# A change to a kernel

A Trainium2 kernel in Tile. Each change is traced through the code before it is run; then its result is given, and at the end why.

## The inputs

From the reference program:

~~~python
D_MODEL = 2048
BATCH = 1
SEQ = 256
DEPTH = 1
N_MEM = 256
ATT_HEAD_DIM = 128
ATT_WIDTH = D_MODEL // 2
ATT_HEADS = ATT_WIDTH // ATT_HEAD_DIM
MOBA_BLOCK = 256
MOBA_TOPK = 3
Q_CHUNK = 64
SGU_WIDTH = D_MODEL // 2
SGU_CHUNK = 128
SGU_GROUP_DIM = 128
SGU_GROUPS = SGU_WIDTH // SGU_GROUP_DIM
MEM_HEADS = 4
MEM_WIDTH = D_MODEL // 2
MEM_HEAD_DIM = MEM_WIDTH // MEM_HEADS
N_BRANCH = 3
DN_ALPHA = (2 * DEPTH) ** 0.25
DN_BETA = (8 * DEPTH) ** -0.25
LN_EPS = 1e-5
IN_WIDTHS = (ATT_WIDTH, ATT_WIDTH, ATT_WIDTH, ATT_WIDTH,
             SGU_WIDTH, SGU_WIDTH, SGU_WIDTH,
             MEM_WIDTH, MEM_WIDTH,
             N_BRANCH * D_MODEL)
kernel_name = 'moba_gmlp_memxattn_gated_hybrid'
_first_inputs = setup_inputs
_narrow_inputs = setup_inputs
~~~

The reference program's inputs, by name, type and shape:

~~~text
x: float32 [1, 256, 2048]
mem: float32 [1, 256, 2048]
w_in: float32 [2048, 15360]
w_mem_k: float32 [2048, 1024]
w_mem_v: float32 [2048, 1024]
w_s: float32 [8, 128, 128]
b_s: float32 [8, 128]
ln_v_g: float32 [1024]
ln_v_b: float32 [1024]
w_branch_attn: float32 [1024, 2048]
w_branch_sgu: float32 [1024, 2048]
w_branch_mem: float32 [1024, 2048]
w_out: float32 [2048, 2048]
ln_g: float32 [2048]
ln_b: float32 [2048]
~~~

## The kernel

This version passes the check below.

~~~python
from contextlib import ExitStack
import concourse.bass as bass
import concourse.tile as tile
from concourse import mybir
from concourse.masks import make_identity
from concourse._compat import with_exitstack
F32 = mybir.dt.float32
F32R = mybir.dt.float32r
AF = mybir.ActivationFunctionType
ALU = mybir.AluOpType
AX = mybir.AxisListType
P = 128
D = 2048
S = 256
W = 1024
KT = D // P
NH = 8
MH = 4
ALPHA = 2.0 ** 0.25
EPS = 1e-5
MASKED = -3.0e38
@with_exitstack
def decoder_layer(ctx, tc, xT, memT, x_tok, w_st, w_mv, w_mk, w_zc, w_qc, w_za, w_qk, w_ug, w_zg,
                  w_br, w_o, w_sT, sgu_bc, ln_g, ln_b, out):
    nc = tc.nc
    const = ctx.enter_context(tc.tile_pool(name="const", bufs=1))
    big = ctx.enter_context(tc.tile_pool(name="big", bufs=1))
    wts = ctx.enter_context(tc.tile_pool(name="wts", bufs=1))
    work = ctx.enter_context(tc.tile_pool(name="work", bufs=2))
    dram = ctx.enter_context(tc.tile_pool(name="dram", bufs=1, space=bass.MemoryType.DRAM))
    psum = ctx.enter_context(tc.tile_pool(name="psum", bufs=1, space=bass.MemoryType.PSUM))
    def w1(name, shape=(P, S)):
        return work.tile(list(shape), F32, tag="w1", name=name, bufs=8)
    def w2(name, shape=(P, 512)):
        return work.tile(list(shape), F32, tag="w2", name=name, bufs=6)
    def snap(name, shape=(P, 512)):
        return work.tile(list(shape), F32, tag="snap", name=name, bufs=5)
    def spill(name, shape, dt=F32):
        return dram.tile(list(shape), dt, tag=name, name=name)
    def new_acc(name):
        return psum.tile([P, 512], F32, tag="acc", name=name, bufs=3)
    def new_sps(name):
        return psum.tile([P, 512], F32, tag="sps", name=name, bufs=3)
    def new_aux(name, shape):
        return psum.tile(list(shape), F32, tag="aux", name=name, bufs=2)
    def split(hi, lo, v):
        nc.scalar.activation(hi, v, AF.Copy)
        nc.vector.tensor_tensor(lo, v, hi.bitcast(F32), op=ALU.subtract)
    late, pending = [], []
    def step(run):
        old = late[:]
        del late[:]
        run()
        for fn in old:
            fn()
    def tick():
        for item in list(pending):
            item.pop(0)()
            if not item:
                pending.remove(item)
    def flush():
        while late:
            step(lambda: None)
        while pending:
            tick()
    chunks, held_at = [], {}
    raw, ready, act_raw = {}, [], {}
    ptr = {"load": 0, "half": 0}
    hold = {}
    loaded = {}
    riders = {}
    def load_chunk(i):
        if 0 < i < 20:
            with tc.issue_after(loaded[i - 1].ins):
                load_one(i)
        else:
            load_one(i)
        for fn in riders.pop(i, ()):
            with tc.issue_after(loaded[i].ins):
                fn()
    def load_one(i):
        if i % 3 == 2 and i < 16 or i >= OUT and (i - OUT) % 3 == 2:
            t = big.tile([P, 2, 1024], F32, tag="vg", name=f"raw{i}")
        else:
            t = wts.tile([P, 2, 1024], F32, tag="raw", name=f"raw{i}", bufs=2)
        raw[i] = t
        if i < 8:
            a = w2(f"mraw{i}", (P, 2, S))
            act_raw[i] = a
            if i == 0:
                for kk in range(2):
                    nc.sync.dma_start(a[:, kk], memT[:, kk])
                    for c in (slice(0, 512), slice(512, 1024)):
                        loaded[i] = nc.sync.dma_start(t[:, kk, c], chunks[i][:, kk, c])
                return
            nc.sync.dma_start(a, memT[:, 2 * i:2 * i + 2, :])
        for h in range(2) if i < 4 else (slice(0, 2),):
            loaded[i] = nc.sync.dma_start(t[:, h], chunks[i][:, h])
    def room_after(i):
        return i - 3 if i <= 16 or i >= OUT + 2 else i - 2
    def load_after(c):
        while ptr["load"] < len(chunks) and room_after(ptr["load"]) <= c:
            ptr["load"] += 1
            load_chunk(ptr["load"] - 1)
    def prep_half():
        i, h = divmod(ptr["half"], 2)
        ptr["half"] += 1
        if i in held_at:
            hi, lo = held_at[i](h)
            split(hi, lo, raw[i][:, h].rearrange("p (k c) -> p k c", c=S))
        else:
            hi = wts.tile([P, 1024], F32R, tag="hi", name=f"hi{i}_{h}", bufs=3)
            lo = wts.tile([P, 1024], F32R, tag="lo", name=f"lo{i}_{h}", bufs=3)
            n = 512 if i == 0 else 1024
            for c in range(0, 1024, n):
                split(hi[:, c:c + n], lo[:, c:c + n], raw[i][:, h, c:c + n])
            ready.append((hi, lo))
        if h == 1:
            del raw[i]
            load_after(i)
    def c_half(ahead=2):
        while len(ready) < ahead + 1 and ptr["half"] < 2 * len(chunks):
            prep_half()
        return ready.pop(0)
    for w in (w_mv, w_mk, w_zc, w_qc):
        chunks += [w[j] for j in range(8)]
    chunks += [w_za[j] for j in range(3)]
    chunks += [w_br[2 * 8 + j] for j in range(8)]
    chunks += [w_za[j] for j in range(3, 8)]
    chunks += [w_qk[j] for j in range(16)]
    chunks += [w_ug[j] for j in range(3)]
    chunks += [w_br[j] for j in range(8)]
    chunks += [w_ug[j] for j in range(3, 8)]
    chunks += [w_zg[j] for j in range(8)]
    chunks += [w_br[8 + j] for j in range(8)]
    def held(i, kh):
        def dst(h):
            k0 = 8 * kh + 4 * h
            if not hold:
                hold[0] = big.tile([P, KT, 2 * S], F32R, tag="hl", name="hold")
                hold[1] = [wts.tile([P, 4, 2 * S], F32R, tag=("rA", "rB")[q % 2], name=f"hold{q}",
                                    bufs=(2, 4)[q % 2]) for q in range(4)]
            t = hold[0][:, k0:k0 + 4] if i == 0 else hold[1][k0 // 4]
            return t[:, :, 0:S], t[:, :, S:2 * S]
        return dst
    OUT = len(chunks)
    for j in range(16):
        chunks.append(w_o[j])
        if j in (4, 7, 10, 13):
            held_at[len(chunks) - 1] = held(*divmod((4, 7, 10, 13).index(j), 2))
    chunks = [c.rearrange("p (h f) -> p h f", h=2) for c in chunks]
    def channels_mm(ps, x, hi, lo, first, last):
        nc.tensor.matmul(ps, hi, x, start=first, stop=False)
        return nc.tensor.matmul(ps[:, S:2 * S], lo, x[:, 0:S], start=False, stop=last)
    def channel_tile(xs, name, fin):
        ps = new_acc(name)
        for h in range(2):
            hi, lo = c_half()
            for k in range(8):
                c = slice(k * P, (k + 1) * P)
                channels_mm(ps, xs(8 * h + k), hi[:, c], lo[:, c], h == 0 and k == 0, h == 1 and k == 7)
            if h == 1:
                def done():
                    fin(ps)
                    tick()
                late.append(done)
            yield
    def joined(out_ap, ps, name):
        lo = w1(f"{name}l")
        nc.scalar.activation(lo, ps[:, S:2 * S], AF.Copy)
        nc.vector.tensor_tensor(out_ap, ps[:, 0:S], lo, op=ALU.add)
    def rstd_of(mv, n, name):
        v = work.tile([P, n], F32, tag="rs_v", name=f"{name}v")
        r = work.tile([P, n], F32, tag="rs_r", name=f"{name}r")
        t = work.tile([P, n], F32, tag="rs_t", name=f"{name}t")
        nc.vector.tensor_scalar(v, mv[:, :, 1], EPS, None, op0=ALU.add)
        nc.scalar.activation(r, v, AF.Sqrt)
        nc.vector.reciprocal(r, r)
        nc.vector.tensor_tensor(t, r, r, op=ALU.mult)
        nc.vector.tensor_tensor(t, t, v, op=ALU.mult)
        nc.vector.tensor_scalar(t, t, -0.5, 1.5, op0=ALU.mult, op1=ALU.add)
        nc.vector.tensor_tensor(r, r, t, op=ALU.mult)
        return r
    zero = const.tile([P, P], F32, name="zero")
    nc.vector.memset(zero, 0.0)
    warm = new_aux("warm", (P, P))
    for i in range(8):
        nc.tensor.matmul(warm, zero, zero, start=True, stop=True)
    ident = const.tile([P, P], F32, name="ident")
    make_identity(nc, ident)
    mask = const.tile([P, 384], F32, name="mask")
    nc.gpsimd.memset(mask, 0.0)
    for c0 in (0, 256):
        nc.gpsimd.affine_select(out=mask[:, c0:c0 + P], in_=mask[:, c0:c0 + P], compare_op=ALU.is_ge,
                                fill=MASKED, base=0, pattern=[[-1, P]], channel_multiplier=1)
    xhl = big.tile([P, KT, 2 * S], F32R, tag="hl", name="xhl")
    xT_v = xT.rearrange("p (f g k) s -> g p f k s", f=2, g=2)
    xhl_v = xhl.rearrange("p (f g k) s -> g p f k s", f=2, g=2)
    xf_d = {(f, g): spill(f"xf{f}_{g}", (P, 4, 2 * P)) for f in (1, 2, 3, 4) for g in range(2)}
    def x_stages():
        X, F = {}, {}
        def load(g):
            def go():
                X[g] = wts.tile([P, 2, 4, S], F32, tag="rB", name=f"X{g}", bufs=4)
                nc.sync.dma_start(X[g], xT_v[g])
            return go
        def parts(g, f):
            return lambda: split(xhl_v[g][:, f, :, 0:S], xhl_v[g][:, f, :, S:2 * S], X[g][:, f])
        def sums(g):
            def go():
                F[g] = [snap(f"F{g}{i}", (P, 4, P)) for i in range(4)]
                a11, a12 = (X[g][:, f, :, 0:P] for f in range(2))
                a21, a22 = (X[g][:, f, :, P:S] for f in range(2))
                s1, s2, s3, s4 = F[g]
                nc.vector.tensor_tensor(s1, a21, a22, op=ALU.add)
                nc.vector.tensor_tensor(s2, s1, a11, op=ALU.subtract)
                nc.vector.tensor_tensor(s3, a11, a21, op=ALU.subtract)
                nc.vector.tensor_tensor(s4, a12, s2, op=ALU.subtract)
            return go
        def sum_parts(g, i):
            def go():
                t = wts.tile([P, 4, 2 * P], F32R, tag="xsf", name=f"xw{g}{i}", bufs=3)
                split(t[:, :, 0:P], t[:, :, P:2 * P], F[g][i])
                late.append(lambda: nc.sync.dma_start(xf_d[i + 1, g], t.bitcast(F32)))
            return go
        return ([load(0), load(1)], [fn for g in range(2) for fn in
                                     [parts(g, 0), parts(g, 1), sums(g)] + [sum_parts(g, i) for i in range(4)]])
    x_loads, x_work = x_stages()
    UNITS = 8
    PRODUCTS = ("M1", "M5", "M6", "M3", "M7", "M4", "M2")
    FORM = {"M5": 1, "M6": 2, "M3": 4, "M7": 3}
    rt, shl, xsf, sp = {}, {}, {}, {}
    def s_load(u, blk, h):
        if u >= UNITS:
            return
        tag, bufs = ("rA", 2) if blk == 0 else ("rB", 4)
        t = wts.tile([P, 2048], F32, tag=tag, name=f"b{blk}_{u}_{h}", bufs=bufs)
        nc.sync.dma_start(t, w_st[u, blk, h])
        rt[u, blk, h] = t
    B11, B12, B22, B21 = range(4)
    def s_sum(s):
        u, r = divmod(s, 14)
        if u >= UNITS:
            return
        p, h = divmod(r, 2)
        other = {"M5": B12, "M6": B22, "M4": B21}.get(PRODUCTS[p])
        if other is not None:
            o = rt[u, B11, h]
            nc.vector.tensor_tensor(o, rt[u, other, h], o, op=ALU.subtract)
    def s_prep(s):
        u, r = divmod(s, 14)
        if u >= UNITS:
            return
        p, h = divmod(r, 2)
        p = PRODUCTS[p]
        if p in FORM:
            t = wts.tile([P, 4, 2 * P], F32R, tag="xsf", name=f"xf{s}", bufs=3)
            nc.sync.dma_start(t.bitcast(F32), xf_d[FORM[p], h])
            xsf[s] = t
        b = lambda blk: rt[u, blk, h]
        sub = lambda o, x, y: nc.vector.tensor_tensor(o, x, y, op=ALU.subtract)
        src = {"M1": B11, "M5": B11, "M6": B11, "M4": B11, "M3": B22, "M7": B12, "M2": B21}[p]
        hi = wts.tile([P, 2048], F32R, tag="shl", name=f"sh{s}", bufs=4)
        lo = wts.tile([P, 2048], F32R, tag="shl", name=f"sl{s}", bufs=4)
        split(hi, lo, b(src))
        shl[s] = (hi, lo)
        if p == "M3":
            sub(b(B12), b(B22), b(B12))
            s_load(u, B21, h)
        elif p == "M7":
            s_load(u + 1, B12, h)
        elif p == "M4":
            s_load(u + 1, B11, h)
        elif p == "M2":
            s_load(u + 1, B22, h)
    def s_stream(finish):
        bank, kept = {}, {}
        def keep(name, ps):
            kept[name] = snap(name)
            nc.scalar.activation(kept[name], ps, AF.Copy)
        def result(u, t, n, ps, name):
            r = kept[name]
            nc.vector.tensor_tensor(r, ps, r, op=ALU.add)
            finish(u, t, n, r)
        def evacuate(u, p):
            if p == "M1":
                keep(f"k1_{u}", bank["b"])
            elif p == "M5":
                keep(f"k5_{u}", bank["d"])
            elif p == "M6":
                keep(f"k6_{u}", bank["b"])
            elif p == "M3":
                result(u, 0, 1, bank["d"], f"k6_{u}")
            elif p == "M7":
                keep(f"k7_{u}", bank["b"])
                result(u, 1, 1, bank["b"], f"k5_{u}")
            elif p == "M4":
                result(u, 1, 0, bank["c"], f"k7_{u}")
            else:
                result(u, 0, 0, bank["a"], f"k1_{u}")
        BANK = {"M1": "b", "M6": "b", "M7": "b", "M5": "d", "M3": "d", "M4": "c", "M2": "a"}
        for s in range(14 * UNITS):
            u, r = divmod(s, 14)
            p, h = divmod(r, 2)
            p = PRODUCTS[p]
            if h == 0 and p in ("M1", "M5", "M4", "M2"):
                bank[BANK[p]] = new_sps(f"s{p}_{u}")
            ps = bank[BANK[p]]
            hi, lo = shl.pop(s)
            for kk in range(4):
                k = 4 * h + kk
                if p in FORM:
                    ah, al = xsf[s][:, kk, 0:P], xsf[s][:, kk, P:2 * P]
                else:
                    k += 0 if p == "M1" else 8
                    t = P if p == "M4" else 0
                    ah, al = xhl[:, k, t:t + P], xhl[:, k, S + t:S + t + P]
                c = slice(kk * 512, (kk + 1) * 512)
                first = h == 0 and kk == 0 and p in ("M1", "M5", "M4", "M2")
                last = h == 1 and kk == 3
                nc.tensor.matmul(ps, ah, hi[:, c], start=first, stop=False, skip_group_check=True)
                nc.tensor.matmul(ps, ah, lo[:, c], start=False, stop=False, skip_group_check=True)
                nc.tensor.matmul(ps, al, hi[:, c], start=False, stop=last, skip_group_check=True)
            xsf.pop(s, None)
            s_sum(s + 3)
            s_prep(s + 2)
            if h == 1:
                late.append(lambda u=u, p=p: evacuate(u, p))
            yield
    memhl = [wts.tile([P, 4, 2 * S], F32R, tag="shl", name=f"memhl{q}", bufs=4) for q in range(4)]
    mem_k = lambda k: memhl[k // 4][:, k % 4, :]
    x_k = lambda k: xhl[:, k, :]
    mv_d = {(t, n): spill(f"mv{t}{n}", (P, 512)) for t in range(2) for n in range(2)}
    mk_d = [spill(f"mk{j}", (P, S)) for j in range(8)]
    def store(dst, src):
        late.append(lambda: nc.sync.dma_start(dst, src))
    def mem_values():
        ps = [[new_acc(f"mv{t}{n}") if t + n < 2 else new_sps(f"mv{t}{n}") for n in range(2)] for t in range(2)]
        for kp in range(8):
            if kp == 0:
                load_after(-1)
            a = act_raw.pop(kp)
            n = 1 if kp == 0 else 2
            for c in range(0, 2, n):
                k = 2 * kp + c
                d = memhl[k // 4][:, k % 4:k % 4 + n]
                split(d[:, :, 0:S], d[:, :, S:2 * S], a[:, c:c + n])
            for kk in range(2):
                k = 2 * kp + kk
                hi, lo = c_half(1 if k == 0 else 2)
                xh, xl = ([mem_k(k)[:, o + t * P:o + (t + 1) * P] for t in range(2)] for o in (0, S))
                for t in range(2):
                    for lhs, rhs in ((xh[t], hi), (xh[t], lo), (xl[t], hi)):
                        for n in range(2):
                            nc.tensor.matmul(ps[t][n], lhs, rhs[:, n * 512:(n + 1) * 512],
                                             start=(k == 0 and rhs is hi and lhs is xh[t]),
                                             stop=(k == KT - 1 and lhs is xl[t]))
                yield
        def evacuate():
            for t in range(2):
                for n in range(2):
                    v = w2(f"mvs{t}{n}")
                    if n:
                        nc.scalar.activation(v, ps[t][n], AF.Copy)
                    else:
                        nc.vector.tensor_copy(v, ps[t][n])
                    store(mv_d[t, n], v)
        late.append(evacuate)
    def mem_keys():
        for j in range(8):
            def fin(ps, j=j):
                v = w1(f"mk{j}")
                joined(v, ps, f"mk{j}")
                store(mk_d[j], v)
            yield from channel_tile(mem_k, f"mk{j}", fin)
    def run(gen):
        left = [True]
        def go():
            left[0] = next(gen, "end") != "end"
        while left[0]:
            step(go)
            yield
    first = lambda blk, h: lambda: s_load(0, blk, h)
    riders.update({4: [x_loads[0]], 6: [x_loads[1]], 9: [first(B12, 0)], 11: [first(B12, 1)],
                   13: [first(B11, 0)], 14: [first(B11, 1)], 16: [first(B22, 0)], 17: [first(B22, 1)]})
    for _ in run(mem_values()):
        pass
    for i, _ in enumerate(run(mem_keys())):
        if x_work:
            x_work.pop(0)()
    while x_work:
        x_work.pop(0)()
        step(lambda: None)
    s_prep(0)
    s_prep(1)
    s_sum(2)
    yhl = {}
    def new_y(b):
        yhl[b] = big.tile([P, NH, 2 * S], F32R, tag="y", name=f"yhl{b}")
    def put_y(b, j, y):
        split(yhl[b][:, j, 0:S], yhl[b][:, j, S:2 * S], y)
    def gate_tiles(w, func, d, tiles=range(8)):
        for j in tiles:
            def fin(ps, j=j):
                v = w1(f"{w}{j}")
                joined(v, ps, f"{w}{j}")
                nc.scalar.activation(v, v, func)
                store(d[j], v)
            yield from channel_tile(x_k, f"{w}{j}", fin)
    szc_d, sza_d, gu_d = ([spill(f"{n}{j}", (P, S)) for j in range(8)] for n in ("szc", "sza", "gu"))
    MSC = float(2 * P) ** -0.5
    def mem_head(h, q):
        st = {}
        def fetch():
            st["k"] = w2(f"mkh{h}", (P, 2, S))
            st["v"] = w2(f"mvh{h}", (P, 2, S))
            for kk in range(2):
                nc.sync.dma_start(st["k"][:, kk], mk_d[2 * h + kk])
            for t in range(2):
                nc.sync.dma_start(st["v"][:, t], mv_d[t, h // 2][:, (h % 2) * S:(h % 2 + 1) * S])
        def scores():
            ps = new_aux(f"ms{h}", (P, 2, S))
            for t in range(2):
                for kk in range(2):
                    nc.tensor.matmul(ps[:, t], q[kk][:, t * P:(t + 1) * P], st["k"][:, kk],
                                     start=(t == 0 and kk == 0), stop=(t == 1 and kk == 1), skip_group_check=True)
            mx = work.tile([P, 2], F32, tag="mx", name=f"mmx{h}")
            sm = work.tile([P, 2], F32, tag="sm", name=f"msm{h}")
            nc.vector.tensor_reduce(mx, ps, axis=AX.X, op=ALU.max)
            nc.vector.tensor_scalar(mx, mx, -MSC, None, op0=ALU.mult)
            p = w2(f"mp{h}", (P, 2, S))
            for t in range(2):
                nc.scalar.activation(p[:, t], ps[:, t], AF.Exp, bias=mx[:, t:t + 1], scale=MSC,
                                     accum_out=sm[:, t:t + 1])
            nc.vector.reciprocal(sm, sm)
            for t in range(2):
                nc.scalar.activation(p[:, t], p[:, t], AF.Copy, scale=sm[:, t:t + 1])
            st["p"] = p
        def transposes():
            ps = new_aux(f"mpt{h}", (P, 2, S))
            for mi in range(2):
                for t in range(2):
                    nc.tensor.transpose(ps[:, mi, t * P:(t + 1) * P], st["p"][:, t, mi * P:(mi + 1) * P], ident)
            st["pt"] = w2(f"mptT{h}", (P, 2, S))
            nc.scalar.activation(st["pt"], ps, AF.Copy)
            st["z"] = [w1(f"szc{h}{dt}") for dt in range(2)]
            for dt in range(2):
                nc.sync.dma_start(st["z"][dt], szc_d[2 * h + dt])
        def values():
            ps = new_aux(f"mo{h}", (P, 2, S))
            for dt in range(2):
                for mi in range(2):
                    nc.tensor.matmul(ps[:, dt], st["v"][:, mi, dt * P:(dt + 1) * P], st["pt"][:, mi],
                                     start=(dt == 0 and mi == 0), stop=(dt == 1 and mi == 1), skip_group_check=True)
            for dt in range(2):
                y = st["z"][dt]
                nc.vector.tensor_tensor(y, ps[:, dt], y, op=ALU.mult)
                put_y(2, 2 * h + dt, y)
        return fetch, [scores, transposes, values]
    def mem_attention():
        for h in range(MH):
            q = [w1(f"qc{h}{kk}") for kk in range(2)]
            fetch, stages = mem_head(h, q)
            fetch()
            for kk in range(2):
                def fin(ps, kk=kk, q=q):
                    joined(q[kk], ps, f"qc{h}{kk}")
                yield from channel_tile(x_k, f"qc{h}_{kk}", fin)
            late.append(lambda stages=stages: pending.append(stages))
    SC = float(P) ** -0.5
    va_d = {(t, n): spill(f"va{t}{n}", (P, 512)) for t in range(2) for n in range(2)}
    def moba_head(h, q, k):
        st = {}
        def scores():
            ps = new_aux(f"s{h}", (P, 384))
            nc.tensor.matmul(ps[:, 0:P], q[:, 0:P], k[:, 0:P], start=True, stop=False, skip_group_check=True)
            nc.tensor.matmul(ps[:, P:384], q[:, P:S], k, start=False, stop=True, skip_group_check=True)
            p = w2(f"p{h}", (P, 384))
            nc.vector.scalar_tensor_tensor(p, ps, SC, mask, op0=ALU.mult, op1=ALU.add)
            mx = work.tile([P, 2], F32, tag="mx", name=f"mx{h}")
            sm = work.tile([P, 2], F32, tag="sm", name=f"sm{h}")
            for i, sl in enumerate((slice(0, P), slice(P, 384))):
                nc.vector.tensor_reduce(mx[:, i:i + 1], p[:, sl], axis=AX.X, op=ALU.max, negate=True)
            for i, sl in enumerate((slice(0, P), slice(P, 384))):
                nc.scalar.activation(p[:, sl], p[:, sl], AF.Exp, bias=mx[:, i:i + 1], scale=1.0,
                                     accum_out=sm[:, i:i + 1])
            nc.vector.reciprocal(sm, sm)
            for i, sl in enumerate((slice(0, P), slice(P, 384))):
                nc.scalar.activation(p[:, sl], p[:, sl], AF.Copy, scale=sm[:, i:i + 1])
            st["p"] = p
            st["v"], st["z"] = w1(f"vah{h}", (P, 2, P)), w1(f"sza{h}")
            for t in range(2):
                nc.sync.dma_start(st["v"][:, t], va_d[t, h // 4][:, (h % 4) * P:(h % 4 + 1) * P])
            nc.sync.dma_start(st["z"], sza_d[h])
        def transposes():
            ps = new_aux(f"pt{h}", (P, 384))
            for i in range(3):
                nc.tensor.transpose(ps[:, i * P:(i + 1) * P], st["p"][:, i * P:(i + 1) * P], ident)
            st["pt"] = w2(f"ptT{h}", (P, 384))
            nc.scalar.activation(st["pt"], ps, AF.Copy)
        def values():
            ps = new_aux(f"o{h}", (P, S))
            nc.tensor.matmul(ps, st["v"][:, 0], st["pt"][:, 0:S], start=True, stop=False, skip_group_check=True)
            nc.tensor.matmul(ps[:, P:S], st["v"][:, 1], st["pt"][:, S:384], start=False, stop=True,
                             skip_group_check=True)
            y = st["z"]
            nc.vector.tensor_tensor(y, ps, y, op=ALU.mult)
            put_y(0, h, y)
        return [scores, transposes, values]
    def block_attention():
        for h in range(NH):
            q, k = w1(f"qT{h}"), w1(f"kT{h}")
            for t, n in ((q, "q"), (k, "k")):
                def fin(ps, t=t, n=n):
                    joined(t, ps, f"{n}{h}")
                yield from channel_tile(x_k, f"{n}{h}", fin)
            late.append(lambda h=h, q=q, k=k: pending.append(moba_head(h, q, k)))
    vg = [None]
    vstat = {}
    def sgu_norm():
        v = vg[0]
        vst = work.tile([P, 2, 2, 6], F32, tag="vst", name="vst")
        vmv = work.tile([P, 2, 2], F32, tag="vmv", name="vmv")
        def first():
            for t in range(2):
                for n in range(2):
                    c = slice(n * 512, (n + 1) * 512)
                    nc.scalar.activation(v[:, t, c], v[:, t, c], AF.Gelu_apprx_tanh)
                    nc.vector.bn_stats(vst[:, t, n], v[:, t, c])
        def second():
            for t in range(2):
                nc.vector.bn_aggr(vmv[:, t], vst[:, t].rearrange("p a b -> p (a b)"))
            vr = rstd_of(vmv, 2, "vg")
            for t in range(2):
                nc.vector.tensor_scalar(v[:, t], v[:, t], vmv[:, t, 0:1], vr[:, t:t + 1], op0=ALU.subtract,
                                        op1=ALU.mult)
        return [first, second]
    def sgu_gate(j):
        st = {}
        def fetch():
            st["c"] = w2(f"sc{j}", (P, 3, P))
            st["w"] = w1(f"ws{j}", (P, P))
            st["u"] = w1(f"gu{j}")
            nc.sync.dma_start(st["c"], sgu_bc[j].partition_broadcast(P))
            nc.sync.dma_start(st["w"], w_sT[:, j * P:(j + 1) * P])
            nc.sync.dma_start(st["u"], gu_d[j])
            nc.gpsimd.affine_select(out=st["w"], in_=st["w"], compare_op=ALU.is_ge,
                                    fill=0.0, base=0, pattern=[[1, P]], channel_multiplier=-1)
        def scale():
            v = vg[0][:, :, j * P:(j + 1) * P]
            for i, op in ((0, ALU.mult), (1, ALU.add)):
                nc.vector.tensor_tensor(v, v, st["c"][:, i][:, None, :].to_broadcast([P, 2, P]), op=op)
        def mix(z):
            ps = new_aux(f"mix{j}", (P, 2, P))
            for c in range(2):
                nc.tensor.matmul(ps[:, c], vg[0][:, c, j * P:(j + 1) * P], st["w"], start=(c == 0), stop=(c == 1),
                                 skip_group_check=True)
            m = w1(f"m{j}", (P, 2, P))
            nc.vector.tensor_tensor(m, ps, st["c"][:, 2][:, None, :].to_broadcast([P, 2, P]), op=ALU.add)
            m2 = m.rearrange("p c t -> p (c t)")
            nc.vector.tensor_tensor(m2, m2, st["u"], op=ALU.mult)
            nc.vector.tensor_tensor(m2, m2, z, op=ALU.mult)
            put_y(1, j, m2)
        return fetch, scale, mix
    def gating():
        for j in range(8):
            fetch, scale, mix = sgu_gate(j)
            fetch()
            def fin(ps, j=j, scale=scale, mix=mix):
                scale()
                z = w1(f"zg{j}")
                joined(z, ps, f"zg{j}")
                nc.scalar.activation(z, z, AF.Silu)
                pending.append([lambda: None, lambda: mix(z)])
            yield from channel_tile(x_k, f"zg{j}", fin)
    gl_d = {(b, t, n): spill(f"gl{b}{t}{n}", (P, 512)) for b in range(3) for t in range(2) for n in range(4)}
    mc_d = {(i, t, n): spill(f"mc{i}{t}{n}", (P, 512)) for i in range(2) for t in range(2) for n in range(4)}
    mhl = []
    def gated_branch(b, order):
        for n in range(4):
            ps = [new_acc(f"b{b}_{n}{t}") for t in range(2)]
            g, prev = {}, {}
            for t in range(2):
                g[t] = w2(f"sg{b}{t}{n}")
                nc.sync.dma_start(g[t], gl_d[b, t, n])
                nc.scalar.activation(g[t], g[t], AF.Sigmoid)
            for half in range(4):
                hi, lo = c_half()
                for kk in range(2):
                    k = 2 * half + kk
                    c = slice(kk * 512, (kk + 1) * 512)
                    for t in range(2):
                        yh, yl = (yhl[b][:, k, o + t * P:o + (t + 1) * P] for o in (0, S))
                        nc.tensor.matmul(ps[t], yh, hi[:, c], start=(k == 0), stop=False)
                        nc.tensor.matmul(ps[t], yh, lo[:, c], start=False, stop=False)
                        nc.tensor.matmul(ps[t], yl, hi[:, c], start=False, stop=(k == 7))
                if half == 3:
                    late.append(lambda n=n, ps=ps, g=g: gated(b, order, n, ps, g))
                elif n == 0:
                    late.append(tick)
                yield
    def gated(b, order, n, ps, g):
        for t in range(2):
            if order:
                prev = w2(f"mp{b}{t}{n}")
                nc.sync.dma_start(prev, mc_d[order - 1, t, n])
            nc.vector.tensor_tensor(g[t], ps[t], g[t], op=ALU.mult)
            if order:
                nc.vector.tensor_tensor(g[t], g[t], prev, op=ALU.add)
            if order < 2:
                store(mc_d[order, t, n], g[t])
            else:
                pending.append([lambda t=t: merged(n, t, g[t])])
        tick()
    def merged(n, t, m):
        if t == 0:
            mhl.append(wts.tile([P, 4, 2 * S], F32R, tag="shl", name=f"mhl{n}", bufs=4))
        ps = new_aux(f"mT{n}{t}", (P, 4, P))
        for i in range(4):
            nc.tensor.transpose(ps[:, i], m[:, i * P:(i + 1) * P], ident)
        split(mhl[n][:, :, t * P:(t + 1) * P], mhl[n][:, :, S + t * P:S + (t + 1) * P], ps)
    def s_finish(u, t, n, r):
        if u in GATES:
            b, half = GATES[u]
            store(gl_d[b, t, 2 * half + n], r)
        elif u == 2:
            store(va_d[t, n], r)
        else:
            if vg[0] is None:
                vg[0] = big.tile([P, 2, W], F32, tag="vg", name="vg")
            nc.scalar.activation(vg[0][:, t, n * 512:(n + 1) * 512], r, AF.Copy)
            if (t, n) == (0, 0):
                pending.append(sgu_norm())
    GATES = {0: (2, 0), 1: (2, 1), 3: (0, 0), 4: (0, 1), 6: (1, 0), 7: (1, 1)}
    def classic():
        yield from gate_tiles("zc", AF.Silu, szc_d)
        new_y(2)
        yield from mem_attention()
        yield from gate_tiles("za", AF.Silu, sza_d, range(3))
        yield from gated_branch(2, 0)
        yield from gate_tiles("za", AF.Silu, sza_d, range(3, 8))
        new_y(0)
        yield from block_attention()
        yield from gate_tiles("ug", AF.Gelu_apprx_tanh, gu_d, range(3))
        yield from gated_branch(0, 1)
        yield from gate_tiles("ug", AF.Gelu_apprx_tanh, gu_d, range(3, 8))
        new_y(1)
        yield from gating()
        yield from gated_branch(1, 2)
    S_STEPS = 14 * UNITS
    KINDS = ([(16, 1.2), (16, 1.75), (6, 1.2), (16, 1.3), (10, 1.2), (32, 1.65), (6, 1.9), (16, 1.8), (10, 1.4),
              (16, 1.9), (16, 1.9)])
    C_COST = [cost for n, cost in KINDS for _ in range(n)]
    DUE = {38: 14, 46: 28, 64: 42, 102: 56, 110: 70, 126: 84, 144: 98, 152: 112}
    S_COST = 3.2
    def pace(share):
        plan, busy, time, s = [], 0.0, 0.0, 0
        for i, cost in enumerate(C_COST):
            busy, time, n = busy + cost, time + 2.35, 0
            lag = max(busy - share * time, -2.0)
            busy = share * time + lag
            while i >= 4 and s < S_STEPS and n < 2 and (busy + S_COST <= share * (time + 2.25) or
                                                        any(i + 3 >= at and s < due for at, due in DUE.items())):
                busy, time, s, n = busy + S_COST, time + 2.25, s + 1, n + 1
            plan.append(n)
        return plan, s
    share = 0.80
    while pace(share)[1] < S_STEPS or sum(pace(share)[0][:148]) < S_STEPS:
        share += 0.005
    plan = pace(share)[0]
    cs, ss = classic(), s_stream(s_finish)
    for i, _ in enumerate(run(cs)):
        for _ in range(plan[i] if i < len(plan) else 0):
            step(lambda: next(ss))
    flush()
    xres = big.tile([P, 2, D], F32, tag="y", name="xres")
    nc.sync.dma_start(xres, x_tok.rearrange("t p d -> p t d"))
    g_bc = wts.tile([P, D], F32, tag="rB", name="g_bc", bufs=4)
    nc.sync.dma_start(g_bc, ln_g.partition_broadcast(P))
    b_bc = wts.tile([P, D], F32, tag="rB", name="b_bc", bufs=4)
    nc.sync.dma_start(b_bc, ln_b.partition_broadcast(P))
    fst = work.tile([P, 2, 8, 6], F32, tag="fst", name="fst", bufs=1)
    def out_mm(ps, t, k, hi, lo, n, first, last):
        m = mhl[k // 4][:, k % 4]
        mh, ml = m[:, t * P:(t + 1) * P], m[:, S + t * P:S + (t + 1) * P]
        nc.tensor.matmul(ps[:, 0:n], mh, hi, start=first, stop=False)
        nc.tensor.matmul(ps[:, 0:n], mh, lo, start=False, stop=False)
        nc.tensor.matmul(ps[:, 0:n], ml, hi, start=False, stop=last)
    def residual(ps, t, c0, n):
        r = xres[:, t, c0:c0 + n]
        nc.vector.scalar_tensor_tensor(r, r, ALPHA, ps[:, 0:n], op0=ALU.mult, op1=ALU.add)
        for c in range(c0, c0 + n, 256):
            nc.vector.bn_stats(fst[:, t, c // 256], xres[:, t, c:c + 256])
    def normalise(t):
        mv2 = work.tile([P, 1, 2], F32, tag="fmv", name=f"fmv{t}")
        nc.vector.bn_aggr(mv2[:, 0], fst[:, t].rearrange("p a b -> p (a b)"))
        rs = rstd_of(mv2, 1, f"f{t}")
        for c0, n in ((0, 512), (512, 512), (1024, 512), (1536, 256), (1792, 256)):
            c = slice(c0, c0 + n)
            r = xres[:, t, c]
            nc.vector.scalar_tensor_tensor(r, r, mv2[:, 0, 0:1], g_bc[:, c], op0=ALU.subtract, op1=ALU.mult)
            nc.vector.scalar_tensor_tensor(r, r, rs[:, 0:1], b_bc[:, c], op0=ALU.mult, op1=ALU.add)
            nc.sync.dma_start(out[t, :, c], r)
    for n in range(3):
        ps = [new_acc(f"o{n}_{t}") for t in range(2)]
        for kq in range(8):
            hi, lo = c_half()
            for kk in range(2):
                k = 2 * kq + kk
                c = slice(kk * 512, (kk + 1) * 512)
                for t in range(2):
                    out_mm(ps[t], t, k, hi[:, c], lo[:, c], 512, k == 0, k == KT - 1)
        for t in range(2):
            residual(ps[t], t, n * 512, 512)
    for t in range(2):
        for i, c0 in enumerate((1536, 1792)):
            ps = new_sps(f"o{3 + i}_{t}")
            for k in range(KT):
                v = hold[0][:, k] if i == 0 else hold[1][k // 4][:, k % 4]
                out_mm(ps, t, k, v[:, 0:S], v[:, S:2 * S], S, k == 0, k == KT - 1)
            residual(ps, t, c0, S)
        normalise(t)
_ARGS = ['xT', 'memT', 'x_tok', 'w_st', 'w_mv', 'w_mk', 'w_zc', 'w_qc', 'w_za', 'w_qk', 'w_ug', 'w_zg',
         'w_br', 'w_o', 'w_sT', 'sgu_bc', 'ln_g', 'ln_b']
def _layout(inputs):
    import numpy as np
    a = {n: np.asarray(v) for n, v in inputs.items()}
    def act_t(v):
        return v[0].T.reshape(KT, P, S).transpose(1, 0, 2)
    def stat(w):
        k, n = w.shape
        return w.reshape(k // P, P, n // P, P).transpose(2, 1, 0, 3).reshape(n // P, P, k)
    def mov(w):
        return w.reshape(8, 2, P, W).transpose(0, 2, 1, 3).reshape(8, P, 2 * W)
    def blocks(w):
        b = w.reshape(2, 2, 4, P, 2, 512).transpose(0, 4, 1, 3, 2, 5).reshape(2, 2, 2, P, D)
        return np.stack([b[0, 0], b[0, 1], b[1, 1], b[1, 0]])
    w_in = a["w_in"]
    col = lambda i, n=W: w_in[:, i * W:i * W + n]
    q, k = stat(col(0)), stat(col(1))
    br = [a[n].reshape(2, 4, P, 4, 512).transpose(3, 0, 2, 1, 4).reshape(8, P, D)
          for n in ("w_branch_attn", "w_branch_sgu", "w_branch_mem")]
    wide = a["w_out"][:, :1536].reshape(4, 4, P, 3, 512).transpose(3, 0, 2, 1, 4).reshape(12, P, D)
    narrow = a["w_out"][:, 1536:].reshape(2, 8, P, 2, S).transpose(3, 0, 2, 1, 4).reshape(4, P, D)
    w_o = [wide[:4], narrow[:1], wide[4:6], narrow[1:2], wide[6:8], narrow[2:3], wide[8:10], narrow[3:], wide[10:]]
    gate = lambda b, half: col(9 + 2 * b + half)
    return {
        "xT": act_t(a["x"]),
        "memT": act_t(a["mem"]),
        "x_tok": a["x"].reshape(2, P, D),
        "w_st": np.stack([blocks(w) for w in (gate(2, 0), gate(2, 1), col(2), gate(0, 0), gate(0, 1), col(5),
                                              gate(1, 0), gate(1, 1))]),
        "w_mv": mov(a["w_mem_v"]),
        "w_mk": stat(a["w_mem_k"]),
        "w_zc": stat(col(8)),
        "w_qc": stat(col(7)),
        "w_za": stat(col(3)),
        "w_qk": np.stack([q, k], 1).reshape(16, P, D),
        "w_ug": stat(col(4)),
        "w_zg": stat(col(6)),
        "w_br": np.concatenate(br, 0),
        "w_o": np.concatenate(w_o, 0),
        "w_sT": a["w_s"].transpose(2, 0, 1).reshape(P, W),
        "sgu_bc": np.stack([v.reshape(8, P) for v in (a["ln_v_g"], a["ln_v_b"], a["b_s"])], 1),
        "ln_g": a["ln_g"],
        "ln_b": a["ln_b"],
    }
def kernel(**inputs):
    import numpy as _np
    import concourse.bacc as _bacc
    import concourse.tile as _tile
    from concourse import mybir as _mybir
    from concourse.bass_utils import run_bass_kernel_spmd as _run
    nc = _bacc.Bacc("TRN2", target_bir_lowering=False, num_devices=1, dynamic_dma_scratch_size=1024)
    laid = _layout(inputs)
    arrays, args = {}, []
    for name in _ARGS:
        v = _np.ascontiguousarray(laid[name])
        arrays[f"in_{name}_dram"] = v
        args.append(nc.dram_tensor(f"in_{name}_dram", v.shape, _mybir.dt.from_np(v.dtype), kind="ExternalInput").ap())
    args.append(nc.dram_tensor("out_0_dram", (2, P, D), F32, kind="ExternalOutput").ap())
    with _tile.TileContext(nc, schedule_with_timeline_sim=True) as tc:
        decoder_layer(tc, *args)
    r = _run(nc, [arrays], core_ids=[0])
    return _np.asarray(r.results[0]["out_0_dram"]).reshape(1, S, D)
~~~

## The check

Each version is built for the chip and then run in the instruction-level simulator with its race detector on. The run must end, and the outputs must be finite and agree with the reference within bounds. A version can fail by a data race, a semaphore race, a deadlock, NaN or inf, wrong values, a read of memory that it has not written, or a refusal by the build. The simulator fills memory that was never written with NaN and refuses most reads of bytes that still belong to an earlier tile. Tile gives a tile its slot at its first write; tiles of one tag take their slots in the order in which the code first writes them, while other ready work may be reordered; a deadlock over slots is found when the kernel is built. The race detector takes semaphore waits and drains, with what follows from them, as order. Queue order serves between TensorE's matmuls and transposes, except in the row-tile case below; on another engine it does not order a compute instruction's write after an earlier compute instruction's read, whatever the distance. It also counts as data races, when nothing orders them, two engines on one PSUM bank and 32-partition quadrant, reads included; two matmuls from different row tiles of one tiling mode into one bank and quadrant; and two Pool instructions in which different Q7 cores both read or both write the same 16 partitions, the cores being counted from each operand's start partition. A wait on an engine's compute instruction covers its earlier compute instructions. Most reads of SBUF or PSUM bytes last written under another tensor's name are refused, padding included.

## Change 1, to the kernel above

~~~diff
--- before.py
+++ after.py
@@ -20,7 +20,7 @@
 EPS = 1e-5
 MASKED = -3.0e38
 @with_exitstack
-def decoder_layer(ctx, tc, xT, memT, x_tok, w_st, w_mv, w_mk, w_zc, w_qc, w_za, w_qk, w_ug, w_zg,
+def decoder_layer(ctx, tc, xT, memT, x_tok, w_st, w_mv, w_mk, w_zc, w_qc, w_za, w_qk, w_zg,
                   w_br, w_o, w_sT, sgu_bc, ln_g, ln_b, out):
     nc = tc.nc
     const = ctx.enter_context(tc.tile_pool(name="const", bufs=1))
@@ -128,10 +128,9 @@
     chunks += [w_br[2 * 8 + j] for j in range(8)]
     chunks += [w_za[j] for j in range(3, 8)]
     chunks += [w_qk[j] for j in range(16)]
-    chunks += [w_ug[j] for j in range(3)]
+    chunks += [w_zg[j] for j in range(3)]
     chunks += [w_br[j] for j in range(8)]
-    chunks += [w_ug[j] for j in range(3, 8)]
-    chunks += [w_zg[j] for j in range(8)]
+    chunks += [w_zg[j] for j in range(3, 8)]
     chunks += [w_br[8 + j] for j in range(8)]
     def held(i, kh):
         def dst(h):
@@ -226,7 +225,7 @@
         return ([load(0), load(1)], [fn for g in range(2) for fn in
                                      [parts(g, 0), parts(g, 1), sums(g)] + [sum_parts(g, i) for i in range(4)]])
     x_loads, x_work = x_stages()
-    UNITS = 8
+    UNITS = 9
     PRODUCTS = ("M1", "M5", "M6", "M3", "M7", "M4", "M2")
     FORM = {"M5": 1, "M6": 2, "M3": 4, "M7": 3}
     rt, shl, xsf, sp = {}, {}, {}, {}
@@ -407,7 +406,8 @@
                 nc.scalar.activation(v, v, func)
                 store(d[j], v)
             yield from channel_tile(x_k, f"{w}{j}", fin)
-    szc_d, sza_d, gu_d = ([spill(f"{n}{j}", (P, S)) for j in range(8)] for n in ("szc", "sza", "gu"))
+    szc_d, sza_d, szg_d = ([spill(f"{n}{j}", (P, S)) for j in range(8)] for n in ("szc", "sza", "szg"))
+    gu_d = {(t, n): spill(f"gu{t}{n}", (P, 4, P)) for t in range(2) for n in range(2)}
     MSC = float(2 * P) ** -0.5
     def mem_head(h, q):
         st = {}
@@ -543,7 +543,8 @@
             st["u"] = w1(f"gu{j}")
             nc.sync.dma_start(st["c"], sgu_bc[j].partition_broadcast(P))
             nc.sync.dma_start(st["w"], w_sT[:, j * P:(j + 1) * P])
-            nc.sync.dma_start(st["u"], gu_d[j])
+            for t in range(2):
+                nc.sync.dma_start(st["u"][:, t * P:(t + 1) * P], gu_d[t, j // 4][:, j % 4])
             nc.gpsimd.affine_select(out=st["w"], in_=st["w"], compare_op=ALU.is_ge,
                                     fill=0.0, base=0, pattern=[[1, P]], channel_multiplier=-1)
         def scale():
@@ -563,9 +564,17 @@
             put_y(1, j, m2)
         return fetch, scale, mix
     def gating():
-        for j in range(8):
+        def behind(j):
             fetch, scale, mix = sgu_gate(j)
             fetch()
+            z = w1(f"szg{j}")
+            nc.sync.dma_start(z, szg_d[j])
+            pending.append([scale, lambda: mix(z)])
+        for j in range(3, 8):
+            fetch, scale, mix = sgu_gate(j)
+            fetch()
+            if j < 6:
+                late.append(lambda j=j: behind(j - 3))
             def fin(ps, j=j, scale=scale, mix=mix):
                 scale()
                 z = w1(f"zg{j}")
@@ -625,13 +634,22 @@
             store(gl_d[b, t, 2 * half + n], r)
         elif u == 2:
             store(va_d[t, n], r)
+        elif u == 6:
+            late.append(lambda: channel_major(t, n, r))
         else:
             if vg[0] is None:
                 vg[0] = big.tile([P, 2, W], F32, tag="vg", name="vg")
             nc.scalar.activation(vg[0][:, t, n * 512:(n + 1) * 512], r, AF.Copy)
             if (t, n) == (0, 0):
                 pending.append(sgu_norm())
-    GATES = {0: (2, 0), 1: (2, 1), 3: (0, 0), 4: (0, 1), 6: (1, 0), 7: (1, 1)}
+    def channel_major(t, n, r):
+        ps = new_aux(f"uT{t}{n}", (P, 4, P))
+        for i in range(4):
+            nc.tensor.transpose(ps[:, i], r[:, i * P:(i + 1) * P], ident)
+        v = w2(f"uv{t}{n}", (P, 4, P))
+        nc.scalar.activation(v, ps, AF.Gelu_apprx_tanh)
+        store(gu_d[t, n], v)
+    GATES = {0: (2, 0), 1: (2, 1), 3: (0, 0), 4: (0, 1), 7: (1, 0), 8: (1, 1)}
     def classic():
         yield from gate_tiles("zc", AF.Silu, szc_d)
         new_y(2)
@@ -641,17 +659,16 @@
         yield from gate_tiles("za", AF.Silu, sza_d, range(3, 8))
         new_y(0)
         yield from block_attention()
-        yield from gate_tiles("ug", AF.Gelu_apprx_tanh, gu_d, range(3))
+        yield from gate_tiles("zg", AF.Silu, szg_d, range(3))
         yield from gated_branch(0, 1)
-        yield from gate_tiles("ug", AF.Gelu_apprx_tanh, gu_d, range(3, 8))
         new_y(1)
         yield from gating()
         yield from gated_branch(1, 2)
     S_STEPS = 14 * UNITS
-    KINDS = ([(16, 1.2), (16, 1.75), (6, 1.2), (16, 1.3), (10, 1.2), (32, 1.65), (6, 1.9), (16, 1.8), (10, 1.4),
-              (16, 1.9), (16, 1.9)])
+    KINDS = ([(16, 1.2), (16, 1.75), (6, 1.2), (16, 1.3), (10, 1.2), (32, 1.65), (6, 1.9), (16, 1.8), (10, 2.2),
+              (16, 1.9)])
     C_COST = [cost for n, cost in KINDS for _ in range(n)]
-    DUE = {38: 14, 46: 28, 64: 42, 102: 56, 110: 70, 126: 84, 144: 98, 152: 112}
+    DUE = {38: 14, 46: 28, 64: 42, 102: 56, 110: 70, 114: 84, 118: 98, 128: 112, 136: 126}
     S_COST = 3.2
     def pace(share):
         plan, busy, time, s = [], 0.0, 0.0, 0
@@ -665,7 +682,7 @@
             plan.append(n)
         return plan, s
     share = 0.80
-    while pace(share)[1] < S_STEPS or sum(pace(share)[0][:148]) < S_STEPS:
+    while pace(share)[1] < S_STEPS or sum(pace(share)[0][:134]) < S_STEPS:
         share += 0.005
     plan = pace(share)[0]
     cs, ss = classic(), s_stream(s_finish)
@@ -720,7 +737,7 @@
                 out_mm(ps, t, k, v[:, 0:S], v[:, S:2 * S], S, k == 0, k == KT - 1)
             residual(ps, t, c0, S)
         normalise(t)
-_ARGS = ['xT', 'memT', 'x_tok', 'w_st', 'w_mv', 'w_mk', 'w_zc', 'w_qc', 'w_za', 'w_qk', 'w_ug', 'w_zg',
+_ARGS = ['xT', 'memT', 'x_tok', 'w_st', 'w_mv', 'w_mk', 'w_zc', 'w_qc', 'w_za', 'w_qk', 'w_zg',
          'w_br', 'w_o', 'w_sT', 'sgu_bc', 'ln_g', 'ln_b']
 def _layout(inputs):
     import numpy as np
@@ -748,7 +765,7 @@
         "xT": act_t(a["x"]),
         "memT": act_t(a["mem"]),
         "x_tok": a["x"].reshape(2, P, D),
-        "w_st": np.stack([blocks(w) for w in (gate(2, 0), gate(2, 1), col(2), gate(0, 0), gate(0, 1), col(5),
+        "w_st": np.stack([blocks(w) for w in (gate(2, 0), gate(2, 1), col(2), gate(0, 0), gate(0, 1), col(5), col(4),
                                               gate(1, 0), gate(1, 1))]),
         "w_mv": mov(a["w_mem_v"]),
         "w_mk": stat(a["w_mem_k"]),
@@ -756,7 +773,6 @@
         "w_qc": stat(col(7)),
         "w_za": stat(col(3)),
         "w_qk": np.stack([q, k], 1).reshape(16, P, D),
-        "w_ug": stat(col(4)),
         "w_zg": stat(col(6)),
         "w_br": np.concatenate(br, 0),
         "w_o": np.concatenate(w_o, 0),
~~~

### Trace

1. The hunks, in order.
   - The signature, `_ARGS` and `_layout` drop `w_ug`. `col(4)` enters `w_st` at index 6.
   - The chunk list now has 3 `w_zg`, 8 `w_br`, 5 `w_zg`, 8 `w_br` after `w_qk`.
   - `UNITS` goes from 8 to 9.
   - `gu_d` becomes four (P, 4, P) DRAM tiles, and `szg_d` is eight new (P, S) tiles.
   - `sgu_gate.fetch` fills `st["u"]` by two DMAs.
   - `gating` runs j = 3..7 and adds `behind(j - 3)` for 0..2. These use tags `w1` (8 slots), `w2` (6) and `aux` (2 PSUM slots).
   - `s_finish` gains unit 6 through `channel_major` (aux, w2, DRAM). `GATES`, `classic`, `KINDS`, `DUE` and the 134 bound change.

2. Do the chunks match their consumers? Chunks before `OUT`: 32 + 3 + 8 + 5 + 16 + 3 + 8 + 5 + 8 = 88. `classic` consumes zc 8, qc 8, za 3, branch 2, za 5, qk 16, zg 3, branch 0, zg 5, branch 1, in the same order. `OUT` is taken with `len(chunks)`, so the `vg` and `room_after` tests move with it. This closes.

3. Do the units match? `w_st` has nine entries: gates (2,0), (2,1), col 2, gates (0,0), (0,1), col 5, col 4, gates (1,0), (1,1). `GATES` names 0, 1, 3, 4, 7, 8. Unit 2 goes to `va_d`, unit 6 to `channel_major`, unit 5 to `vg`. `s_load` stops at `u >= UNITS`. The indices agree.

4. Is `gu_d` right? `r` is token rows by 512 channels. Transpose i puts channels on partitions and 128 tokens on the free axis, so `gu_d[t, n][:, i]` is group 4n + i. The fetch reads `gu_d[t, j // 4][:, j % 4]` into columns t*P. Four fp32 transposes of 128 columns fill one 2 KiB bank. The Gelu is evaluated by ScalarE from PSUM into SBUF, which is legal.

5. Are spills written before they are read? The classic steps are: zg 96..101, branch 0 102..117, gating 118..127, branch 1 128..143. With 126 stream steps within the first 134, the pace settles at a share near 1.03. That is about 1.4 stream steps per 1.2-cost step and 0.87 per qk step, so s is near 73 at step 64 and near 100 at step 96. Units 5 and 6 (due 84 and 98) are therefore done before gating at 118. Unit 8 ends by i = 133; its evacuation comes at 134, its store at 135 and its read at 136 (n = 2). This is tight but ordered.

6. Does `mhl0` (tag `shl`, 4 slots) collide with a stream still running? `gated` for n = 0 runs near 131 or 132 and ticks at once, so `mhl0` may be written among the last pairs. It takes one slot. The other three still carry a hi/lo pair at a time, each freed by its own matmuls, which do not read `mhl0`. No cycle.

7. Now `w1` in `gating`. Each `fetch` writes `w` and `u`. `fin` first writes the `joined` low tile, then z. `mix` writes m. `mix` makes the last reads of w (its matmul) and of u, z (after m). Ticks come from `done`, after `fin`. The old loop seems to reach nine: w, u for j, j+1, j+2, then z(j), lo(j+1), z(j+1). It closes because the matmul of `mix(j)` needs no `w1` slot, only an aux slot. It can run early and free w(j), while m(j) comes later. That escape is limited by the two aux slots, since an aux tile is freed only when m has read it.

8. First trips of the new loop. At j = 3, `fetch` writes w3, u3. The late `behind(0)` writes w0, u0 and loads z0 from `szg_d[0]`, which was stored at the zg steps. Live: 5. After the second half, `fetch(4)` writes w4, u4 and `done(3)` writes lo3 and z3, in either relative order depending on whether a stream step intervenes. The tick in `done(3)` pops only `scale` of 0 and the empty entry of 3. No m has been written yet.

9. `late.append(lambda j=j: behind(j - 3))` at j = 4 then runs `behind(1)` one step after the first half of tile 4. That is before `done(4)`, which is queued only by the second half. So w1, u1, z1 of group 1 are written in code before the tick that issues `mix(0)` and `mix(3)`. The code order on the tag is w3, u3, w0, u0, z0, {w4, u4, lo3, z3}, w(1), u(1), z(1), and only later lo4, z4, m0, m3.

10. Can the early matmuls of step 7 save it? Count slots.
    - After z3, lo3 is free. Without any escape, the live tiles are w3, u3, z3, w0, u0, z0, w4, u4: eight.
    - The matmul of `mix(0)` takes aux slot one and frees w0; w(1) takes that slot.
    - The matmul of `mix(3)` takes aux slot two and frees w3; u(1) takes that slot.
    - Live now: u3, z3, u0, z0, w4, u4, w(1), u(1). All eight are held, and z(1) is the next first write.

11. What could free a ninth place?
    - u0 and z0 are read last by the two multiplies into m0. m0 is first written after z(1) on the same tag, so it cannot have a slot. The same holds for u3, z3 and m3.
    - w4 is freed by the matmul of `mix(4)`, and w(1) by that of `mix(1)`. Both need an aux slot, and the two are held by the results of `mix(0)` and `mix(3)`, which are read only by the writes of m0 and m3.
    - u4 and u(1) need m4 and m(1), later still.
    - Could another tick run earlier? The last tick of branch 0 comes with step 118, before `behind(0)` is queued. Stream steps call no tick in `evacuate` or `s_finish`.

    So z(1) waits for m0 and m0 waits behind z(1). Both orders of step 8 lead to the same eight holders, so a stream step in between does not help.

12. Remaining places, briefly. The `w2` tiles `sc0`, `sc3`, `sc4`, `sc1`, `sc5` come close to its six slots, but the `w1` cycle already stands first. `new_y(1)` follows the matmuls of branch 0, whose reads of the old y are all issued by then.

13. Weighing. The arithmetic, spills and chunk order hold. The three extra tiles per `behind`, held across a later tick, exceed the eight `w1` slots even with two mixes running ahead into both aux slots. The cycle does not depend on the schedule, and a slot deadlock is found when the kernel is built. The forecast is a deadlock over tag `w1` at `szg1`.

Verdict before the run: it deadlocks (chance of passing: 8 in 100).

### Result

The version deadlocked.

~~~text
DeadlockException: Deadlock detected!
Tile raw90_7464 (needed by I-7465, InstDMACopy from kernel.py::98) is waiting for a slot of tag 'vg' of pool 'big' (bufs=1); all of that tag's slots are held by vg_4337.
Tile sc6_6895 (needed by I-6898, InstDMACopy from kernel.py::544) is waiting for a slot of tag 'w2' of pool 'work' (bufs=6); all of that tag's slots are held by sc0_6684, sc1_6778, sc2_6860, sc3_6629, sc4_6718, sc5_6788.
Tile szg1_6786 (needed by I-6787, InstDMACopy from kernel.py::571) is waiting for a slot of tag 'w1' of pool 'work' (bufs=8); all of that tag's slots are held by gu0_6686, gu1_6780, gu3_6631, gu4_6720, szg0_6692, ws1_6779, ws4_6719, zg3_6749.
Tile mix1_6931 (needed by I-6932, InstMatmult from kernel.py::557) is waiting for a slot of tag 'aux' of pool 'psum' (bufs=2); all of that tag's slots are held by mix0_6824, mix3_6833.
Tile zg7_7024 (needed by I-7029, InstMatmult from kernel.py::152) is waiting for a slot of tag 'acc' of pool 'psum' (bufs=3); all of that tag's slots are held by zg4_6726, zg5_6796, zg6_6903.
Tile raw82_7049 (needed by I-7050, InstDMACopy from kernel.py::98) is waiting for a slot of tag 'raw' of pool 'wts' (bufs=2); all of that tag's slots are held by raw80_6874, raw81_6956.
Tile hi80_1_7045 (needed by I-7047, InstActivation from kernel.py::47) is waiting for a slot of tag 'hi' of pool 'wts' (bufs=3); all of that tag's slots are held by hi79_0_6904, hi79_1_6952, hi80_0_7025.
If the tiles on a line above must be live at the same time, raise bufs= for their tag or give some of them another tag.
  line 798, in kernel: with _tile.TileContext(nc, schedule_with_timeline_sim=True) as tc:
~~~

## Trying a fix

Steps 10 and 11 found it: `szg1` waits on tag `w1`, whose eight slots have exactly the listed holders, while `mix0` and `mix3` fill `aux`. A repair must issue m0 before group 1's fetches; finishing each group inside `behind` does so without more SBUF.

~~~diff
--- before.py
+++ after.py
@@ -570,5 +570,6 @@
             z = w1(f"szg{j}")
             nc.sync.dma_start(z, szg_d[j])
-            pending.append([scale, lambda: mix(z)])
+            scale()
+            mix(z)
         for j in range(3, 8):
             fetch, scale, mix = sgu_gate(j)
~~~

At `behind(1)`, ws3, gu3, zg3, ws4, gu4 plus its own three make eight; its matmul frees ws1 for m1. The next tile peaks at eight once the matmul of `mix(3)` frees ws3, as the old loop did. `sc0` and `sc1` also end early. The norm ticks and `new_y(1)` precede `behind(0)`. The risk is that exact fit of eight, and a later fault, at `mhl0` or the raw tiles, that this one hid. Chance of passing: 80 in 100.

The patched version passed the check.

The run confirms that building each extra group whole inside `behind` closes the deadlock with the slot counts unchanged and shows no later fault; the patched version was not run on a chip. It is a cure. It gives up the step between a group's loads and its mix. "must issue m0 before group 1's fetches" is too strong: a change that keeps fewer `w1` tiles alive when `szg1` is due can also break this wait.

## Why change 1 failed

The deciding rule, from the statement of the check, is that tiles of one tag are first written in the order in which the code writes them, so m0 and m3 cannot take a slot before `szg1` does. In the starting kernel one group ran per tile, and an early mix matmul freeing its `ws` tile was enough.

On a chip. The build stops while the instructions are being ordered, so no program exists and nothing reaches a chip.

The trace in hindsight. The forecast was right. Steps 9 to 11 decided it; their eight holders and both `aux` holders are exactly those printed.

Two details are false.
- Step 10: "Without any escape, the live tiles are" eight. The printed numbers put `ws4` and `gu4` before `zg3`. In that order z3 is a ninth tile while lo3 lives, so the matmul of `mix0` had to free `ws0` for it; `ws1` then likely takes lo3's slot. The end state is the same.
- Step 11: "before `behind(0)` is queued". `step` calls `run()` before the old entries, so a tick in step 118 comes after queuing, though before `behind(0)` runs.

Step 12 is true of the five `sc` tiles it counts. The message shows `sc2` in the sixth slot as well, and `sc6` waits behind the six, because `sc0` and `sc3` are not released while m0 and m3, which read them, wait.

The trace named no second fault, and the patched version passed with none.

To carry over. When a software pipeline starts extra groups beside its main loop, list each tag's first writes in code order and count the live tiles at each. Include what an early matmul can free and how many PSUM slots let it run ahead.
